# A change to a kernel

A Trainium2 kernel in Tile for eight cores. Each change is traced through the code before it is run; then its result is given, and at the end why.

## The inputs

From the reference program:

~~~python
D_MODEL = 1024
BATCH = 1
SEQ = 512
DEPTH = 1
SSM_D_INNER = 1024
SSM_HEAD_DIM = 64
SSM_HEADS = SSM_D_INNER // SSM_HEAD_DIM
SSM_GROUPS = 2
SSM_STATE = 128
SSM_CONV = 4
SSM_CHUNK = 128
SSM_XBC = SSM_D_INNER + 2 * SSM_GROUPS * SSM_STATE
SSM_NORM_EPS = 1e-5
NSA_HEADS = 16
NSA_KV_HEADS = 4
NSA_HEAD_DIM = 64
NSA_Q = NSA_HEADS * NSA_HEAD_DIM
NSA_KV = NSA_KV_HEADS * NSA_HEAD_DIM
CMP_BLOCK = 32
CMP_STRIDE = 16
CMP_HIDDEN = NSA_HEAD_DIM
SLC_BLOCK = 64
SLC_TOP_N = 16
N_LOCAL_BLOCKS = 2
FORCED_SCORE = 1e4
WINDOW = 512
SLC_Q_BLOCK = 16
WIN_Q_BLOCK = 128
ROPE_THETA = 10000.0
D_MIX = SSM_D_INNER + NSA_Q
IN_SPLITS = (SSM_D_INNER, SSM_XBC, SSM_HEADS, NSA_Q, 6 * NSA_KV, 3 * NSA_HEADS)
D_IN_PROJ = 5184
D_FF = 2816
FFN_CONV = 3
NORM_EPS = 1e-6
kernel_name = "hymba_ssd_nsa_convffn_layer"
~~~

The reference program's inputs, by name, type and shape, before any split over the cores:

~~~text
x: bfloat16 [1, 512, 1024]
norm1_g: bfloat16 [1, 1024]
w_in: bfloat16 [1, 1024, 5184]
ssm_conv_w: bfloat16 [1, 4, 1536]
ssm_conv_b: bfloat16 [1, 1536]
ssm_dt_bias: bfloat16 [1, 16]
ssm_a_log: bfloat16 [1, 16]
ssm_d: bfloat16 [1, 16]
ssm_norm_g: bfloat16 [1, 1024]
cmp_k_pos: bfloat16 [1, 32, 64]
cmp_k_w1: bfloat16 [1, 2048, 64]
cmp_k_b1: bfloat16 [1, 64]
cmp_k_w2: bfloat16 [1, 64, 64]
cmp_v_pos: bfloat16 [1, 32, 64]
cmp_v_w1: bfloat16 [1, 2048, 64]
cmp_v_b1: bfloat16 [1, 64]
cmp_v_w2: bfloat16 [1, 64, 64]
attn_norm_g: bfloat16 [1, 1024]
w_out: bfloat16 [1, 2048, 1024]
norm2_g: bfloat16 [1, 1024]
ffn_w_up: bfloat16 [1, 1024, 5632]
ffn_conv_w: bfloat16 [1, 3, 5632]
ffn_conv_b: bfloat16 [1, 5632]
ffn_w_down: bfloat16 [1, 2816, 1024]
final_norm_g: bfloat16 [1024]
~~~

## The kernel

This version passes the check below. Parts that the changes do not touch are left out, as marked.

~~~python
import contextlib
import numpy as np
import ml_dtypes
import concourse.bass as bass
from concourse import mybir
from concourse.libnrt import PhysicalAddress, get_dma_mask_from_physical, logical_to_physical_core_id
F = mybir.dt.float32
B = mybir.dt.bfloat16
ALU = mybir.AluOpType
ACTF = mybir.ActivationFunctionType
AX = mybir.AxisListType
ds = bass.ds
NEG = -1e30
def input_shard_spec():
    return {}
def _consts():
    bf = ml_dtypes.bfloat16
    i = np.arange(128)
    R = np.zeros((128, 128))
    for m in range(128):
        if m % 64 < 32:
            R[m + 32, m] = -1.0
        else:
            R[m - 32, m] = 1.0
    sel_s = np.zeros((128, 128))
    sel_w = np.zeros((128, 128))
    for m in range(128):
        sel_s[m % 64, m] = 1.0
        sel_w[64 + m % 64, m] = 1.0
    triu = (i[:, None] <= i[None, :]).astype(np.float64)
    maskT = np.where(i[:, None] <= i[None, :], 0.0, NEG)
    t = np.arange(512)
    n = np.arange(64)
    mcT = np.where((n[:, None] < 31) & (n[:, None] * 16 + 31 <= t[None, :]), 0.0, NEG)
    valid = np.ones((128, 8))
    valid[:31, :] = 0.0
    a = np.arange(64)
    e = np.eye(64)
    z = np.zeros((64, 64))
    tT = np.where(a[:, None] <= a[None, :], 0.0, NEG)
    tT[0] = NEG
    e0, r0 = e.copy(), z.copy()
    e0[0, 0] = 0.0
    r0[0] = 1.0
    tN = np.where(a[:, None] >= a[None, :], 0.0, NEG)
    tN[63] = NEG
    e63, r63 = e.copy(), z.copy()
    e63[63, 63] = 0.0
    r63[63] = 1.0
    nc_ = np.zeros((64, 128))
    nc_[np.minimum(i, 31), i] = 1.0
    grp = np.zeros((64, 128))
    grp[(i + 1) // 16, i] = 1.0
    mg = np.full((64, 128), NEG)
    for g in range(9):
        q = max(16 * g - 1, 0)
        for b in range(4):
            mg[g, b * 32:b * 32 + 32] = np.where((a[:32] < 31) & (a[:32] * 16 + 31 <= b * 128 + q), 0.0, NEG)
    half = np.concatenate([e0, r0, z, e0, tT, e63, z, r63, e63, tN, nc_, grp, mg, mcT], axis=1)
    big = np.concatenate([triu, maskT, valid], axis=1).astype(bf)
    msk = np.concatenate([half, half], axis=0).astype(bf)
    rope = np.concatenate([R, sel_s, R @ sel_s, sel_w, R @ sel_w], axis=1).astype(bf)
    inv = 1.0 / (10000.0 ** (np.arange(0, 64, 2) / 64.0))
    ang = t[None, :] * inv[:, None]
    cs = np.concatenate([np.tile(np.cos(ang), (4, 1)), np.tile(np.sin(ang), (4, 1))], axis=1).astype(bf)
    return big, cs, rope, msk
def kernel(tc, ins, outs):
    nc = tc.nc
    out = outs[0]
    PE, ACT, DVE, POOL, SP = nc.tensor, nc.scalar, nc.vector, nc.gpsimd, nc.sync
    pid = nc.partition_id()
    gid = pid // 4
    kvh = pid // 2
    bignp, csnp, ropenp, msknp = _consts()
    big_d = nc.inline_tensor(bignp, name="c_big")
    cs_d = nc.inline_tensor(csnp, name="c_cs")
    msk_d = nc.inline_tensor(msknp, name="c_msk")
    rope_d = nc.inline_tensor(ropenp, name="c_rope")
    with tc.sbuf_pool(name="sb", bufs=1) as sb, tc.psum_pool(name="psp", bufs=1) as pp, \
            tc.sbuf_pool(name="wk", bufs=2) as wk, \
            tc.manual_schedule():
        def ps1(name="ps1", dt=F, shape=None):
            return pp.tile(shape or [128, 512], dt, tag="ps1", bufs=4, name=name)
        def ps2(name="ps2", dt=F, shape=None):
            return pp.tile(shape or [128, 1024], dt, tag="ps2", bufs=2, name=name)
        def rsq(o, i_, n, e):
            ACT.activation(o, i_, ACTF.Sqrt, scale=1.0 / n, bias=epst[0:o.shape[0], e:e + 1])
            DVE.reciprocal(o, o)
        epst = sb.tile([128, 2], F, name="epst")
        DVE.memset(epst[:, 0:1], 1e-6)
        DVE.memset(epst[:, 1:2], 1e-5)
        junk = sb.tile([128, 1], F, name="junk")
        def preload(fn):
            ACT.activation(junk[:], epst[:, 0:1], fn)
        pcs = ((0, 2), (2, 4), (4, 8))
        h2A = sb.tile([128, 2, 8, 128], B, name="h2A")
        h2B = sb.tile([128, 8, 256], B, name="h2B")
        h2a = [h2A[:, 0, :, :], h2A[:, 1, :, :], h2B[:]]
        r2a = sb.tile([128, 8, 64], F, name="r2a")
        yr = [sb.tile([128, 8, 64], B, name=f"yr{i}") for i in range(2)]
        ur = [sb.tile([128, 8, 64], B, name=f"ur{i}") for i in range(3)]
        ones_b = sb.tile([128, 128], B, name="ones_b")
        DVE.memset(ones_b[:], 1.0)
        cs_ = sb.tile([128, 512], B, name="cs_")
        DVE.memset(cs_[64:128, :], 0.0)
        hs = sb.tile([128, 128], B, name="hs")
        DVE.memset(hs[:], 0.0)
        mpad = sb.tile([128, 3, 128], B, name="mpad")
        DVE.memset(mpad[:], 0.0)
        vca = sb.tile([128, 65], B, name="vca")
        DVE.memset(vca[:], 1.0)
        xpads = []
        for j in range(4):
            xp = sb.tile([128, 516], B, name=f"xpad{j}")
            DVE.memset(xp[:, 0:3], 0.0)
            xpads.append(xp)
        ident = sb.tile([128, 128], B, name="ident")
        prA = sb.tile([8, 128], B, name="prA")
        ACT.dma_start(out=prA[:], in_=ins["norm1_g"][0].rearrange("(a b) -> a b", b=128))
        prow = sb.tile([128, 128], B, name="prow")
        DVE.memset(prow[:], 0.0)
        preload(ACTF.Sqrt)
        cw = ins["ssm_conv_w"][0]
        cb = ins["ssm_conv_b"][0].unsqueeze(0)
        POOL.memset(ident[:], 0.0)
        POOL.affine_select(out=ident[:], in_=ident[:], pattern=[[-1, 128]], compare_op=ALU.not_equal, fill=1.0, base=0, channel_multiplier=1)
        POOL.dma_start(out=prow[15:16, 0:64], in_=ins["cmp_k_b1"][0].unsqueeze(0))
        POOL.dma_start(out=prow[15:16, 64:128], in_=ins["cmp_v_b1"][0].unsqueeze(0))
        POOL.dma_start(out=prow[0:4, :], in_=cw[:, ds(pid * 128, 128)])
        POOL.dma_start(out=prow[12:13, :], in_=cb[:, ds(pid * 128, 128)])
        for o_, i_ in ((prow[4:8, 0:64], cw), (prow[13:14, 0:64], cb)):
            POOL.dma_start(out=o_.rearrange("t (j c) -> t j c", j=2),
                           in_=i_[:, 1024:1536].rearrange("t (j c) -> t j c", j=2)[:, :, ds(pid * 32, 32)])
        xt4 = sb.tile([128, 4, 1024], B, name="xt4", tag="A8")
        xt = [xt4[:, i, :] for i in range(4)]
        xn4 = sb.tile([128, 4, 1024], B, name="xn4", tag="B8")
        for i in range(4):
            SP.dma_start(out=xt[i], in_=ins["x"][0, i * 128:(i + 1) * 128, :])
        wT = sb.tile([128, 8, 896], B, name="wT", tag="WT")
        wN = sb.tile([128, 8, 136], B, name="wN")
        DVE.memset(wT[:, :, 192:256], 0.0)
        win = ins["w_in"][0].rearrange("(k p) c -> p k c", p=128)
        def wload(dst, c0, off, n):
            SP.dma_start(out=dst[:, :, c0:c0 + n], in_=win[:, :, ds(off, n)])
        w2 = sb.tile([128, 192], B, name="w2")
        DVE.memset(w2[:], 0.0)
        prow2 = sb.tile([128, 128], B, name="prow2")
        DVE.memset(prow2[:], 0.0)
        pf = sb.tile([128, 352], B, name="pf")
        DVE.memset(pf[:], 0.0)
        posr = sb.tile([128, 128], B, name="posr")
        DVE.memset(posr[:], 0.0)
        fw = ins["ffn_conv_w"][0]
        fb = ins["ffn_conv_b"][0].unsqueeze(0)
        for k in (0, 4):
            SP.dma_start(out=wT[:, k:k + 4, 0:128], in_=win[:, k:k + 4, ds(pid * 128 + 1024, 128)])
        wload(wT, 128, pid * 32 + 2048, 32)
        wload(wT, 160, pid * 32 + 2304, 32)
        wload(wN, 128, pid * 2 + 2560, 2)
        wload(wN, 130, pid * 6 + 5136, 6)
        cs = sb.tile([128, 1024], B, name="cs", tag="CSY")
        SP.dma_start(out=cs[:], in_=cs_d[:, :])
        wload(wT, 512, pid * 128 + 2576, 128)
        wload(wT, 640, kvh * 64 + 3600 + 512, 64)
        wload(wT, 704, kvh * 64 + 3600 + 1024, 64)
        ropec = sb.tile([128, 640], B, name="ropec")
        SP.dma_start(out=ropec[:], in_=rope_d[:, :])
        wload(wT, 384, pid * 128, 128)
        wload(wT, 768, kvh * 64 + 3600, 64)
        wload(wT, 832, kvh * 64 + 3600 + 256, 64)
        SP.dma_start(out=w2[0:64, 0:64], in_=ins["cmp_k_w2"][0])
        wload(wN, 0, kvh * 64 + 3600 + 768, 64)
        SP.dma_start(out=w2[0:64, 64:128], in_=ins["cmp_k_w2"][0])
        wload(wN, 64, kvh * 64 + 3600 + 1280, 64)
        smallbc = sb.tile([128, 6], B, name="smallbc")
        for j, nm in enumerate(("ssm_dt_bias", "ssm_a_log", "ssm_d")):
            POOL.dma_start(out=smallbc[:, 2 * j:2 * j + 2],
                           in_=ins[nm][0].unsqueeze(0)[:, ds(pid * 2, 2)].to_broadcast([128, 2]))
        big = sb.tile([128, bignp.shape[1]], B, name="big")
        SP.dma_start(out=big[:], in_=big_d[:, :])
        msk = sb.tile([128, 1536], B, name="msk")
        SP.dma_start(out=msk[:], in_=msk_d[:, :])
        SP.dma_start(out=w2[64:128, 128:192], in_=ins["cmp_v_w2"][0])
        pg = [(ins[nm][0] if nm != "final_norm_g" else ins[nm]).rearrange("(a b) -> a b", b=128)
              for nm in ("norm2_g", "ssm_norm_g", "attn_norm_g", "final_norm_g")]
        for j in range(3):
            SP.dma_start(out=prow2[8 * j:8 * j + 8, :], in_=pg[j])
        Rm, selsI, selsR, selwI, selwR = [ropec[:, k * 128:(k + 1) * 128] for k in range(5)]
        triu, maskT = [big[:, k * 128:(k + 1) * 128] for k in range(2)]
        valid = big[:, 256:257]
        mkT = [msk[:, 0:128], msk[:, 128:256], msk[:, 256:320]]
        mkN = [msk[:, 320:448], msk[:, 448:576], msk[:, 576:640]]
        mkC = [msk[:, 640:768], msk[:, 768:896], msk[:, 896:1024]]
        mcT = msk[:, 1024:1536]
        pcA = sb.tile([128, 8], F, name="pcA")
        pwm = ps1("pwm")
        def warm(p, n):
            for _ in range(n):
                PE.matmul(p, lhsT=ones_b[:], rhs=ones_b[:], start=True, stop=True)
        warm(pwm[:, 0:128], 22)
        pt = ps2("pt", B, [128, 1024])
        PE.transpose(pt[:, 0:8], prA[:, :], ident[0:8, 0:8])
        DVE.tensor_copy(pcA[:], pt[:, 0:8])
        hT = [sb.tile([128, 4, 512], B, name=f"hT{i}") for i in range(2)]
        ss = sb.tile([128, 4], F, name="ss")
        rs = sb.tile([128, 4], F, name="rs")
        phs = [[ps1(f"php{a}{b}", B, [128, 4, 256]) for b in range(2)] for a in range(2)]
        def n1_tr(i):
            for k in range(8):
                PE.transpose(phs[i // 2][k // 4][:, k % 4, (i % 2) * 128:(i % 2) * 128 + 128], xt[i][:, k * 128:(k + 1) * 128], ident[:])
        def n1_ev(a):
            sl = slice(a * 256, (a + 1) * 256)
            for k in range(8):
                b = k // 4
                if k < 4:
                    DVE.tensor_scalar(out=hT[b][:, k % 4, sl], in0=phs[a][b][:, k % 4, :], scalar1=pcA[:, k:k + 1], scalar2=None, op0=ALU.mult)
                else:
                    ACT.activation(hT[1][:, k - 4, sl], phs[a][b][:, k % 4, :], ACTF.Copy, scale=pcA[:, k:k + 1])
        for i in range(2):
            ACT.activation(xn4[:, i, :], xt[i], ACTF.Square, accum_out=ss[:, i:i + 1])
        n1_tr(0)
        n1_tr(1)
        n1_ev(0)
        n1_tr(2)
        n1_tr(3)
        n1_ev(1)
        DVE.tensor_tensor_reduce(out=xn4[:, 2, :], in0=xt[2], in1=xt[2], scale=1.0, scalar=0.0,
                                 op0=ALU.mult, op1=ALU.add, accum_out=ss[:, 2:3])
        ACT.activation(xn4[:, 3, :], xt[3], ACTF.Square, accum_out=ss[:, 3:4])
        ACT.activation(rs[:], ss[:], ACTF.Sqrt, scale=1.0 / 1024, bias=epst[:, 0:1])
        DVE.reciprocal(rs[:], rs[:])
        rsh = sb.tile([128, 4], B, name="rsh")
        rsl = sb.tile([128, 4], B, name="rsl")
        DVE.tensor_copy(rsh[:], rs[:])
        DVE.tensor_tensor(rsl[:], rs[:], rsh[:], ALU.subtract)
        xbc = [sb.tile([128, 512], B, name=f"xbc{j}", tag=f"xbc{j}") for j in range(3)]
        opened = contextlib.ExitStack()
        cc = opened.enter_context(tc.collective(replica_groups=[list(range(8))], sems=13,
                                                shared_outs=[xbc[1][:], xbc[2][:], yr[0][:], yr[1][:], h2A[:], h2B[:], r2a[:], ur[0][:], ur[1][:], ur[2][:]]))
        fin = [h2A[:].rearrange("p j r f -> p (j r f)").rearrange("p (r f) -> p r f", f=256), h2B[:]]
        w1 = sb.tile([128, 32, 128], B, name="w1", tag="w1")
        POOL.memset(w1[0:64, :, 64:128], 0.0)
        POOL.memset(w1[64:128, :, 0:64], 0.0)
        xo = sb.tile([128, 1024], B, name="xo")
        vaug = sb.tile([128, 4, 2, 65], B, name="vaug")
        POOL.memset(vaug[:], 1.0)
        trf = sb.tile([128, 256], F, name="trf")
# ... lines 248 to 251 left out
        wo = sb.tile([128, 16, 1024], B, name="wo")
        wov = ins["w_out"][0].rearrange("(k p) c -> p k c", p=128)
        wu = sb.tile([128, 8, 2, 352], B, name="wu")
        wd = [sb.tile([128, 8, 1024], B, name=f"wd{i}", tag=("WD0", "WD1", "WT")[i]) for i in range(3)]
        wdv = ins["ffn_w_down"][0].rearrange("(r q) c -> q r c", q=352)
        def wdload(*ns, gate=True):
            for n in ns:
                i, q = n // 4, n % 4
                w = min(128, 352 - 128 * i)
                if gate:
                    DVE.memset(wd[i][0:w, 2 * q, 0:1], 0.0)
                SP.dma_start(out=wd[i][0:w, 2 * q:2 * q + 2, :], in_=wdv[128 * i:128 * i + w, 2 * q:2 * q + 2, :])
        def projT(c0, name, p=None, lo=0, hi=8, w=128):
            p = ps1(name) if p is None else p
            for k in range(lo, hi):
                PE.matmul(p[0:w, :], lhsT=wT[:, k, c0:c0 + w], rhs=hT[k // 4][:, k % 4, :], start=(k == 0), stop=(k == 7))
            return p
        cosT = sb.tile([128, 512], F, name="cosT", tag="TMT")
        sinT = sb.tile([128, 512], F, name="sinT", tag="TCE")
        def rope_in(p, nm):
            xc = sb.tile([128, 512], B, name=f"xc_{nm}", tag=f"xc_{nm}")
            xs_ = sb.tile([128, 512], B, name=f"xs_{nm}", tag=f"xs_{nm}")
            DVE.tensor_tensor(xc[:], p[:], cosT[:], ALU.mult)
            DVE.tensor_tensor(xs_[:], p[:], sinT[:], ALU.mult)
            return xc, xs_
        def rope_mm(xc, xs_, I, R, dst):
            p = ps1("rp")
            PE.matmul(p[:], lhsT=I, rhs=xc[:], start=True, stop=False)
            PE.matmul(p[:], lhsT=R, rhs=xs_[:], start=False, stop=True)
            ACT.copy(dst, p[:])
        qT = sb.tile([128, 512], B, name="qT", tag="qT")
        kd = [sb.tile([128, 512], B, name=f"kd{j}", tag=f"kd{j}") for j in range(2)]
        kvc = sb.tile([128, 544], B, name="kvc", tag="kvc")
        pc = sb.tile([128, 32], F, name="pc")
        cacc = sb.tile([128, 4, 512], F, name="cacc", tag="A8")
        cac2 = sb.tile([128, 4, 512], F, name="cac2", tag="B8")
        bcS = sb.tile([64, 512], B, name="bcS", tag="sq")
        def conv_a(j, w):
            a_, c_ = cacc[0:w, j, :], cac2[0:w, j, :]
            xp = xpads[j][0:w, :]
            ACT.activation(a_, xp[:, 3:515], ACTF.Identity, scale=pc[0:w, 4 * j + 3:4 * j + 4], bias=pc[0:w, 12 + j:13 + j])
            ACT.activation(c_, xp[:, 1:513], ACTF.Copy, scale=pc[0:w, 4 * j + 1:4 * j + 2])
        def conv_d(j, w):
            a_, c_ = cacc[0:w, j, :], cac2[0:w, j, :]
            xp = xpads[j][0:w, :]
            DVE.scalar_tensor_tensor(out=a_, in0=xp[:, 2:514], scalar=pc[0:w, 4 * j + 2:4 * j + 3], in1=a_, op0=ALU.mult, op1=ALU.add)
            DVE.scalar_tensor_tensor(out=c_, in0=xp[:, 0:512], scalar=pc[0:w, 4 * j:4 * j + 1], in1=c_, op0=ALU.mult, op1=ALU.add)
            POOL.tensor_tensor(a_, a_, c_, ALU.add)
        def conv_s(j, dst, w):
            ACT.activation(dst, cacc[0:w, j, :], ACTF.Silu)
        m_a = sb.tile([128, 3, 8], F, name="m_a")
        def padd(dst, lhs, rhs, stop):
            for h in range(2):
                hp = slice(64 * h, 64 * h + 64)
                PE.matmul(dst[h], lhsT=lhs[hp, :], rhs=rhs[hp, :], start=False, stop=stop, skip_group_check=True)
        def pshift(d, h, i, mt, stop):
            c = 64 * h + 2 * i + h
            PE.matmul(d, lhsT=ident[64 * h:64 * h + 64, c:c + 1].to_broadcast([64, 128]), rhs=mt[64 * h:64 * h + 64, :],
                      start=False, stop=stop, skip_group_check=True)
        def snat(ty, i):
            L = 128 * (i + 1)
            psn = ps2("psn", F, [128, 2, 512])
            for h in range(2):
                hp = slice(64 * h, 64 * h + 64)
                PE.matmul(psn[:, h, 0:L], lhsT=qT[hp, i * 128:(i + 1) * 128], rhs=kd[ty][hp, 0:L], start=True, stop=False, skip_group_check=True)
            for f in range(2):
                padd([psn[:, h, L - 128 + 64 * f:L - 64 + 64 * f] for h in range(2)], mkN[f], mkN[2], f == 1)
            return psn
        def snat2(i):
            L = 128 * (i + 1)
            psn = ps2("psn2", F, [128, 2, 2, 256])
            for ty in range(2):
                for h in range(2):
                    hp = slice(64 * h, 64 * h + 64)
                    PE.matmul(psn[:, h, ty, 0:L], lhsT=qT[hp, i * 128:(i + 1) * 128], rhs=kd[ty][hp, 0:L], start=(ty == 0), stop=False, skip_group_check=True)
            for ty in range(2):
                for f in range(2):
                    padd([psn[:, h, ty, L - 128 + 64 * f:L - 64 + 64 * f] for h in range(2)], mkN[f], mkN[2], ty == 1 and f == 1)
            DVE.tensor_reduce(out=m_a[:, 0:2, 2 * i:2 * i + 2].rearrange("p t h -> p h t"), in_=psn[:, :, :, 0:L], axis=AX.X, op=ALU.max)
        def smax(ty, i, psn):
            DVE.tensor_reduce(out=m_a[:, ty, 2 * i:2 * i + 2], in_=psn[:, :, 0:128 * (i + 1)], axis=AX.X, op=ALU.max)
# ... lines 333 to 342 left out
        rsT = sb.tile([128, 512], F, name="rsT", tag="TEA")
# ... lines 344 to 352 left out
        dtb = sb.tile([128, 6], F, name="dtb")
        DVE.tensor_copy(dtb[:], smallbc[:])
        dcol = sb.tile([128, 1], F, name="dcol")
        DVE.tensor_copy(dcol[0:64, :], dtb[0:64, 4:5])
        DVE.tensor_copy(dcol[64:128, :], dtb[64:128, 5:6])
        dtg = sb.tile([128, 4, 8], F, name="dtg")
        DVE.tensor_tensor(dtg[:], pnd[:], rs[:].unsqueeze(2).to_broadcast([128, 4, 8]), ALU.mult)
        dtr = sb.tile([128, 4, 2], F, name="dtr")
        DVE.tensor_tensor(dtr[:], dtg[:, :, 0:2], dtb[:, 0:2].unsqueeze(1).to_broadcast([128, 4, 2]), ALU.add)
        ddg = sb.tile([128, 128], B, name="ddg")
        DVE.tensor_scalar(out=ddg[:], in0=ident[:], scalar1=dcol[:], scalar2=None, op0=ALU.mult)
        dt_ = sb.tile([128, 4, 2], F, name="dt_")
# ... lines 365 to 370 left out
        POOL.dma_start(out=prow2[24:32, :], in_=pg[3])
# ... lines 372 to 384 left out
        sz = sb.tile([128, 512], B, name="sz", tag="sz")
        conv_s(1, bcS[:], 64)
        def arms():
            for arm in tc.SwitchCoreId([mybir.EngineType.Pool]):
                first = arm.logical - arm.logical % 8
                phys = [logical_to_physical_core_id(first + r, arm.node_id_4, trn_type="TRN2") for r in range(8)]
                yield arm.logical - first, phys, arm
        def mask(a, b):
            return get_dma_mask_from_physical(a, b)
# ... lines 394 to 412 left out
        cosC = sb.tile([128, 512], F, name="cosC", tag="Tseg")
# ... lines 414 to 421 left out
        def pnm(lo, hi):
            for i in range(lo, hi):
                for k in range(8):
                    PE.matmul(pn[:, i, :], lhsT=hT[k // 4][:, k % 4, i * 128:(i + 1) * 128], rhs=wN[:, k, 0:128], start=(k == 0), stop=(k == 7))
# ... lines 426 to 431 left out
        pc2 = sb.tile([128, 32], F, name="pc2")
# ... lines 433 to 441 left out
        pcf = sb.tile([128, 24], F, name="pcf")
        DVE.tensor_copy(pcf[:, 0:16], pt2[:, 32:48])
        DVE.tensor_copy(pcf[0:96, 16:24], pt2[0:96, 48:56])
        def fold(lo, hi, eng=None):
            for k in range(lo, hi):
                if eng is ACT:
                    ACT.activation(wo[:, k, :], wo[:, k, :], ACTF.Copy, scale=pc2[:, 8 + k:9 + k])
                else:
                    (eng or DVE).tensor_scalar(out=wo[:, k, :], in0=wo[:, k, :], scalar1=pc2[:, 8 + k:9 + k], scalar2=None, op0=ALU.mult)
        xdt = sb.tile([128, 8, 64], B, name="xdt")
        xw = sb.tile([128, 8, 64], B, name="xw")
        pxv = px[:].rearrange("p (c d) -> p c d", d=64)
        DVE.tensor_tensor(xdt[:], pxv, dt_[:].rearrange("p c h -> p (c h)").unsqueeze(2).to_broadcast([128, 8, 64]), ALU.mult)
        ah = sb.tile([128, 2], F, name="ah")
        ACT.activation(ah[:], dtb[:, 2:4], ACTF.Exp)
        ge = sb.tile([128, 4, 6], F, name="ge")
        ACT.activation(ge[:], dtg[:, :, 2:8], ACTF.Exp, scale=-1.0)
        da = sb.tile([128, 4, 2], F, name="da")
        da2 = da[:].rearrange("p c h -> p (c h)")
        DVE.scalar_tensor_tensor(out=da[:], in0=dt_[:], scalar=-1.0, in1=ah[:].unsqueeze(1).to_broadcast([128, 4, 2]), op0=ALU.mult, op1=ALU.mult)
        dah = sb.tile([128, 8], B, name="dah")
        DVE.tensor_copy(dah[:], da2)
        dal = sb.tile([128, 8], B, name="dal")
# ... lines 465 to 469 left out
        pcs_ = sb.tile([128, 512], B, name="pcs_", tag="xs_q")
        ACT.copy(pcs_[:], p[:])
        cc_ = sb.tile([128, 512], B, name="cc_", tag="cc_")
        POOL.tensor_tensor(cc_[:], pcs_[:], cosC[:], ALU.mult)
        POOL.tensor_tensor(cs_[0:64, :], pcs_[0:64, :], sinT[0:64, :], ALU.mult)
        pa = ps1("pa")
# ... lines 476 to 480 left out
        bn = sb.tile([128, 384], B, name="bn")
        ACT.copy(bn[:], pxB[:, 0:384])
        acs = sb.tile([128, 24], F, name="acs")
        DVE.tensor_scalar(out=acs[:, 0:8], in0=pa[:, 0:8], scalar1=-1.0, scalar2=None, op0=ALU.mult)
        DVE.tensor_tensor(acs[:, 8:16], pa[:, 8:16], acs[:, 0:8], ALU.add)
        DVE.tensor_copy(acs[:, 16:24], pa[:, 8:16])
        edc = sb.tile([128, 16], F, name="edc")
        ACT.activation(edc[:], acs[:, 8:24], ACTF.Exp)
        s0 = snat(0, 2); smax(0, 2, s0)
        EA = sb.tile([128, 1024], B, name="EA", tag="TEA")
        pA = []
        for q in range(2):
            pA.append(ps1(f"pA{q}"))
            for j in range(4):
                sl = slice(j * 128, (j + 1) * 128)
# ... lines 496 to 501 left out
        xwd = sb.tile([128, 8, 64], B, name="xwd", tag="xs_k")
        POOL.tensor_tensor(xwd[:, 0:4, :], xw[:, 0:4, :], edc[:, 10:14].unsqueeze(2).to_broadcast([128, 4, 64]), ALU.mult)
        POOL.tensor_tensor(xwd[:, 4:6, :], xwd[:, 0:2, :], edc[:, 12:14].unsqueeze(2).to_broadcast([128, 2, 64]), ALU.mult)
        CE = sb.tile([128, 4, 2, 128], B, name="CE", tag="CE")
# ... lines 506 to 508 left out
        seg = sb.tile([128, 1024], B, name="seg", tag="Tseg")
        for q in range(2):
            for j in range(4):
                PE.matmul(pA[q][:, j * 128:(j + 1) * 128], lhsT=ident[:], rhs=maskT, start=False, stop=(j == 3), skip_group_check=True)
            for j in range(4):
                jj = 4 * q + j
                ACT.activation(seg[:, jj * 128:(jj + 1) * 128], pA[q][:, j * 128:(j + 1) * 128], ACTF.Exp, bias=acs[:, jj:jj + 1])
        rope_mm(cc_, cs_, ident[:], Rm, kvc[:, 16:528])
        mTs = [sb.tile([128, 128], B, name=f"mTs{t}") for t in range(3)]
        def mneg(ty):
            DVE.tensor_scalar(out=mpad[:, ty, :].rearrange("p (a b) -> p a b", b=64)[:, :, 0:8],
                              in0=m_a[:, ty, :].unsqueeze(1).to_broadcast([128, 2, 8]), scalar1=-1.0, scalar2=None, op0=ALU.mult)
        def mtp(ty):
            p = ps1("pmT", B, [128, 1024])
            PE.transpose(p[:, 0:128], mpad[:, ty, :], ident[:])
            return p
        def mcp(ty, p):
            DVE.tensor_copy(mTs[ty][:], p[:, 0:128])
        smax(0, 3, s1)
        mneg(0)
        s0 = snat(1, 2)
        ph = ps1("ph")
        p_m = mtp(0)
        pcb = ps1("pcb")
        for c in range(4):
            sl = slice(c * 128, (c + 1) * 128)
            PE.matmul(pcb[:, sl], lhsT=xbc[1][:, sl], rhs=xbc[2][:, sl], start=True, stop=True)
        smax(1, 2, s0)
        mcp(0, p_m)
        s1 = snat(1, 3)
        PT = [sb.tile([128, 4, 2, 512], B, name=f"PT{ty}", tag="AB"[ty] + "8") for ty in range(2)]
        def st(ty, kt):
            q0 = kt * 128
            n = 512 - q0
            pS = ps2("pS", F, [128, 2, 512])
            for h in range(2):
                hp = slice(64 * h, 64 * h + 64)
                PE.matmul(pS[:, h, 0:n], lhsT=kd[ty][hp, q0:q0 + 128], rhs=qT[hp, q0:512], start=True, stop=False, skip_group_check=True)
            for f in range(2):
                padd([pS[:, h, 64 * f:64 * f + 64] for h in range(2)], mkT[f], mkT[2], False)
            for i in range(kt, 4):
                for h in range(2):
                    pshift(pS[:, h, (i - kt) * 128:(i - kt + 1) * 128], h, i, mTs[ty], i == 3)
            ACT.activation(PT[ty][:, kt, :, q0:512], pS[:, :, 0:n], ACTF.Exp, scale=0.125)
        st(0, 0)
        MT = sb.tile([128, 4, 2, 128], B, name="MT", tag="TMT")
        DVE.tensor_tensor(MT[:, 0:2], seg[:, 0:512].rearrange("p (c h l) -> p c h l", c=2, h=2),
                          pcb[:, 0:256].rearrange("p (c l) -> p c l", c=2).unsqueeze(2).to_broadcast([128, 2, 2, 128]), ALU.mult)
        smax(1, 3, s1)
        mneg(1)
        for j in range(32):
            lo, hi = (-1, 31) if j < 16 else (0, 32)
            PE.matmul(ph[:, 1 + lo:1 + hi], lhsT=w1[:, j, :], rhs=kvc[:, 16 + 16 * lo + j:16 + 16 * hi + j - 15:16],
                      start=(j == 0), stop=(j == 31), skip_group_check=True)
        p_m = mtp(1)
        hb = sb.tile([128, 1], F, name="hb")
        DVE.tensor_scalar(out=hb[:], in0=ph[:, 0:1], scalar1=ph[:, 32:33], scalar2=pc[:, 15:16], op0=ALU.add, op1=ALU.add)
        hu = sb.tile([128, 31], F, name="hu")
        DVE.tensor_scalar(out=hu[:], in0=ph[:, 1:32], scalar1=hb[:], scalar2=None, op0=ALU.add)
        he = sb.tile([128, 31], F, name="he")
        ACT.activation(he[:], hu[:], ACTF.Exp, scale=-1.0)
        mcp(1, p_m)
        st(0, 1)
        pst = ps1("pst")
        for c in range(3):
            for b in range(c + 1):
                src = (xw, xwd, xwd)[c - b]
                o = 2 * b + (0, 0, 4)[c - b]
                PE.matmul(pst[:, c * 128:(c + 1) * 128], lhsT=bn[:, b * 128:(b + 1) * 128],
                          rhs=src[:, o:o + 2, :].rearrange("p h d -> p (h d)"), start=(b == 0), stop=(b == c))
        DVE.tensor_scalar(out=he[:], in0=he[:], scalar1=1.0, scalar2=None, op0=ALU.add)
        DVE.reciprocal(he[:], he[:])
        DVE.tensor_tensor(hs[:, 0:31], hu[:], he[:], ALU.mult)
        DVE.tensor_tensor(MT[:, 2:4], seg[:, 512:1024].rearrange("p (c h l) -> p c h l", c=2, h=2),
                          pcb[:, 256:512].rearrange("p (c l) -> p c l", c=2).unsqueeze(2).to_broadcast([128, 2, 2, 128]), ALU.mult)
        st(0, 2)
        pk2 = ps1("pk2")
        PE.matmul(pk2[:, 0:128], lhsT=w2[:, 0:128], rhs=hs[:], start=True, stop=True)
        PE.matmul(pk2[:, 128:192], lhsT=hs[:], rhs=w2[:, 128:192], start=True, stop=True)
        kcT = sb.tile([128, 128], B, name="kcT")
        DVE.tensor_copy(kcT[:], pk2[:, 0:128])
        prv = sb.tile([128, 3, 128], B, name="prv")
        ACT.copy(prv[:].rearrange("p c d -> p (c d)"), pst[:, 0:384])
        st(0, 3)
        pz = [ps1(f"pcn{h}", F, [128, 128]) for h in range(2)]
        for i in range(4):
            for h in range(2):
                hp = slice(64 * h, 64 * h + 64)
                PE.matmul(pz[h][:, i * 32:(i + 1) * 32], lhsT=qT[hp, i * 128:(i + 1) * 128], rhs=kcT[hp, 0:32], start=(i == 0), stop=False, skip_group_check=True)
        padd([pz[h][:] for h in range(2)], mkC[1], mkC[2], True)
        for h in range(2):
            DVE.tensor_reduce(out=m_a[:, 2, :].rearrange("p (i h) -> p h i", h=2)[:, h, :],
                              in_=pz[h][:].rearrange("p (i n) -> p i n", n=32), axis=AX.X, op=ALU.max)
        mneg(2)
        ACT.copy(vca[:, 0:64], pk2[:, 128:192])
        st(1, 0)
        st(1, 1)
        p_m = mtp(2)
        fold(11, 12)
        mcp(2, p_m)
        fold(10, 11)
        py = ps1("py")
        PE.matmul(py[:], lhsT=ddg[:], rhs=xbc[0][:], start=True, stop=False, skip_group_check=True)
        for c in range(4):
            for h in range(2):
                o_ = py[64 * h:64 * h + 64, c * 128:(c + 1) * 128]
                PE.matmul(o_, lhsT=xdt[:, 2 * c + h, :], rhs=MT[:, c, h, :], start=False, stop=(c == 0), skip_group_check=True)
                if c > 0:
                    PE.matmul(o_, lhsT=prv[:, c - 1, h * 64:h * 64 + 64], rhs=CE[:, c, h, :], start=False, stop=True, skip_group_check=True)
        ysend = [sb.tile([128, 8, 64], B, name=f"ysend{b}") for b in range(2)]
        DVE.tensor_tensor(ysend[0][:], py[:].rearrange("p (s t) -> p s t", t=64), sz[:].rearrange("p (s t) -> p s t", t=64), ALU.mult)
        DVE.memset(wu[:, 0, 1, 0:1], 0.0)
        SP.dma_start(out=wu[:, :, 1, :], in_=wuv[:, :, ds(pid * 352 + 2816, 352)])
        wdload(0, 1, 2)
        dfc = sb.tile([128, 3, 128], B, name="dfc", tag="DC")
        dgf = sb.tile([128, 8, 128], B, name="dgf")
        with contextlib.ExitStack() as done:
            done.push(opened.pop_all())
            def xchg(k, o, i_, **kw):
                inc = cc.remote_dma_broadcast_einops(o, i_, remote_sem=cc.sems[k], **kw)
                cc.wait_inc(cc.sems[k], inc, acquire=[o])
            xchg(0, yr[0][:], ysend[0][:], rearrange="R p S f -> S p R f")
            gate = sb.tile([128, 4, 2, 3], F, name="gate")
            gv = gate[:].rearrange("p i h t -> p i (h t)")
            DVE.tensor_scalar(out=gv, in0=ge[:], scalar1=1.0, scalar2=None, op0=ALU.add)
            DVE.reciprocal(gv, gv)
            vld = sb.tile([128, 1], F, name="vld")
            DVE.tensor_copy(vld[:], valid)
            for h in range(2):
                DVE.tensor_scalar(out=gate[:, 0, h, 0:1], in0=gate[:, 0, h, 0:1], scalar1=vld[:], scalar2=None, op0=ALU.mult)
            fold(9, 10)
            fold(13, 14)
            sq = sb.tile([128, 8, 64], B, name="sq", tag="sq")
            DVE.tensor_tensor(sq[:], yr[0][:], yr[0][:], ALU.mult)
            PTc = sb.tile([128, 2, 512], B, name="PTc")
            pS = ps2("pSc", F, [128, 2, 512])
            for h in range(2):
                hp = slice(64 * h, 64 * h + 64)
                PE.matmul(pS[:, h, :], lhsT=kcT[hp, :], rhs=qT[hp, :], start=True, stop=False, skip_group_check=True)
            padd([pS[:, h, :] for h in range(2)], mkC[0], mcT, False)
            for i in range(4):
                for h in range(2):
                    pshift(pS[:, h, i * 128:(i + 1) * 128], h, i, mTs[2], i == 3)
            ACT.activation(PTc[:], pS[:], ACTF.Exp, scale=0.125)
            def pva(i):
                po = ps1("po", F, [128, 512])
                pv_ = po[:, 0:390].rearrange("p (h t d) -> p h t d", h=2, t=3)
                isl = slice(i * 128, (i + 1) * 128)
                for h in range(2):
                    for ty in range(2):
                        for kt in range(i + 1):
                            PE.matmul(pv_[:, h, 1 + ty, :], lhsT=PT[ty][:, kt, h, isl], rhs=vaug[:, kt, ty, :], start=(kt == 0), stop=(kt == i))
                return po, pv_
            def pvc(i, p):
                for h in range(2):
                    PE.matmul(p[1][:, h, 0, :], lhsT=PTc[:, h, i * 128:(i + 1) * 128], rhs=vca[:], start=True, stop=True)
                return p
            def pvm(i):
                return pvc(i, pva(i))
            def pvd(*its):
                cf, tm = [], []
                for i, (po, pv_) in its:
                    cf.append(wk.tile([128, 2, 3], F, name="coef"))
                    DVE.reciprocal(cf[-1][:], pv_[:, :, :, 64])
                for (i, _), c in zip(its, cf):
                    DVE.tensor_tensor(c[:], gate[:, i, :, :], c[:], ALU.mult)
                for (i, (po, pv_)), c in zip(its, cf):
                    tm.append(wk.tile([128, 3, 2, 64], B, name="tmpo"))
                    DVE.tensor_tensor(tm[-1][:].rearrange("p t h d -> p h t d"), pv_[:, :, :, 0:64],
                                      c[:].unsqueeze(3).to_broadcast([128, 2, 3, 64]), ALU.mult)
                return tm
            def po2(i, po, tmp):
                for ty in range(3):
                    PE.matmul(po[:, 0:128], lhsT=tmp[:, ty, :, :].rearrange("p h d -> p (h d)"), rhs=ident[:], start=(ty == 0), stop=(ty == 2))
                ACT.copy(ysend[1][:, 2 * i:2 * i + 2, :], po[:, 0:128].rearrange("p (s t) -> p s t", t=64))
            yg = sb.tile([128, 8, 64], B, name="yg")
            ygn = [sb.tile([128, 4, 64], B, name=f"ygn{g}") for g in range(2)]
            rr = sb.tile([128, 3, 64], F, name="rr")
            p0 = pva(0)
            p1 = pva(1)
            st(1, 2)
            POOL.tensor_tensor(yg[:], yr[0][:], pc2[:, 8:16].unsqueeze(2).to_broadcast([128, 8, 64]), ALU.mult)
            pvc(0, p0)
            (t0,) = pvd((0, p0))
            pvc(1, p1)
            st(1, 3)
            preload(ACTF.Sqrt)
            pxa = ps2("pxa", F, [128, 2, 512])
            pxv_ = pxa[:, 0, :].rearrange("p (m t) -> p m t", t=64)
            for m in range(8):
                PE.matmul(pxv_[:, m, :], lhsT=xo[:, m * 128:(m + 1) * 128], rhs=ident[:, 0:64], start=(m == 0), stop=False, skip_group_check=True)
            pqv = pxa[:, 1, 0:128]
            p2 = pvm(2)
            p3 = pvm(3)
            def ygm(g, eng):
                eng.tensor_tensor(ygn[g][:], yg[:, 4 * g:4 * g + 4, :], rr[:, g, :].unsqueeze(1).to_broadcast([128, 4, 64]), ALU.mult)
            def smm(g, lo, hi):
                for m in range(lo, hi):
                    for r in range(4):
                        PE.matmul(pxv_[:, m, :], lhsT=wo[:, 4 * g + r, m * 128:(m + 1) * 128], rhs=ygn[g][:, r, :], start=False, stop=(g == 1 and m == 7 and r == 3), skip_group_check=True)
            (t1,) = pvd((1, p1))
            for g in range(2):
                for k in range(4):
                    PE.matmul(pqv[:, g * 64:(g + 1) * 64], lhsT=ones_b[:], rhs=sq[:, 4 * g + k, :], start=(k == 0), stop=(k == 3))
            ACT.activation(rr[:, 0:2, :], pqv.rearrange("p (g t) -> p g t", g=2), ACTF.Sqrt, scale=1.0 / 512, bias=epst[:, 1:2])
            po2(0, p0[0], t0)
            po2(1, p1[0], t1)
            DVE.reciprocal(rr[:, 0, :], rr[:, 0, :])
            t2, t3 = pvd((2, p2), (3, p3))
            ygm(0, POOL)
            warm(pxa[:, 1, 256:384], 9)
            smm(0, 0, 2)
            po2(2, p2[0], t2)
            smm(0, 2, 4)
            po2(3, p3[0], t3)
            smm(0, 4, 8)
            xchg(1, yr[1][:], ysend[1][:], rearrange="R p S f -> S p R f")
            fold(15, 16, ACT)
            for t in range(3):
                POOL.tensor_scalar(out=dfc[0:96, t, 0:96], in0=ident[0:96, 0:96], scalar1=pcf[0:96, 20 + t:21 + t], scalar2=None, op0=ALU.mult)
            DVE.reciprocal(rr[:, 1, :], rr[:, 1, :])
            ygm(1, DVE)
            fold(12, 13)
            fold(14, 15)
            wdload(3, 4)
            smm(1, 0, 8)
            sqn = sb.tile([128, 8, 64], B, name="sqn")
            DVE.tensor_tensor(sqn[:], yr[1][:], yr[1][:], ALU.mult)
            pqn = ps1("pqn", F, [128, 64])[:]
            pxb = [ps1(f"pxb{j}", F, [128, b - a, 64]) for j, (a, b) in enumerate(pcs)]
            at = [(j, a, b) for j, (a, b) in enumerate(pcs) for _ in range(a, b)]
            x1 = sb.tile([128, 8, 64], F, name="x1", tag="TMT")
            h2s = [sb.tile([128, b - a, 64], B, name=f"h2s{j}") for j, (a, b) in enumerate(pcs)]
            sq2 = sb.tile([128, 512], B, name="sq2", tag="cc_")
            def omm(m):
                j, a, b = at[m]
                for r in range(8):
                    PE.matmul(pxb[j][:, m - a, :], lhsT=wo[:, 8 + r, m * 128:(m + 1) * 128], rhs=yr[1][:, r, :],
                              start=(m == a and r == 0), stop=(m == b - 1 and r == 7), skip_group_check=True)
            omm(0)
            omm(1)
            for k in range(8):
                PE.matmul(pqn, lhsT=ones_b[:], rhs=sqn[:, k, :], start=(k == 0), stop=(k == 7))
            rsq(rr[:, 2, :], pqn, 1024, 0)
            for m in range(2, 8):
                omm(m)
            for j, (a, b) in enumerate(pcs):
                xh = x1[:, a:b, :]
                DVE.tensor_tensor(xh, pxb[j][:], rr[:, 2, :].unsqueeze(1).to_broadcast([128, b - a, 64]), ALU.mult)
                DVE.tensor_tensor(h2s[j][:], xh, pxv_[:, a:b, :], ALU.add)
                xchg(2 + j, h2a[j], h2s[j][:].rearrange("p m t -> p (m t)"), repeat="R p f -> S p R f")
                if j == 0:
                    for k in (6, 7):
                        ACT.activation(wu[:, k, :, :], wu[:, k, :, :], ACTF.Copy, scale=pc2[:, k:k + 1])
                ACT.activation(sq2[:, 64 * a:64 * b], h2s[j][:].rearrange("p m t -> p (m t)"), ACTF.Square)
            wdload(5)
            def wfold(lo, hi):
                for k in range(lo, hi):
                    DVE.tensor_scalar(out=wu[:, k, :, :], in0=wu[:, k, :, :], scalar1=pc2[:, k:k + 1], scalar2=None, op0=ALU.mult)
            wfold(0, 4)
            pq2 = ps1("pq2", F, [128, 64])
            pwt = ps1("pwt")
            pwm = pwt[:, 0:128]
            warm(pwm, 8)
            for m in range(8):
                if m in (2, 4):
                    warm(pwm, 5)
                PE.matmul(pq2[:], lhsT=ones_b[:], rhs=sq2[:, m * 64:(m + 1) * 64], start=(m == 0), stop=(m == 7))
            warm(pwm, 10)
            r2 = sb.tile([128, 64], F, name="r2")
            rsq(r2[:], pq2[:], 1024, 0)
            wfold(4, 6)
            DVE.tensor_tensor(x1[:], x1[:], pxv_, ALU.add)
            preload(ACTF.Silu)
            xchg(5, r2a[:], r2[:], repeat="R p f -> S p R f")
            wdload(8)
            for m in range(8):
                POOL.tensor_scalar(out=dgf[:, m, :], in0=ident[:], scalar1=pc2[:, 24 + m:25 + m], scalar2=None, op0=ALU.mult)
            h2v = [h2a[j].rearrange("p r (k t) -> p r k t", t=64) for j in range(3)]
            r2v = r2a[:].rearrange("p r t -> p (r t)")
            us = [sb.tile([128, 512], B, name=f"us{i}", tag=("xc_q", "xs_q", "xc_k")[i]) for i in range(3)]
            DVE.memset(us[2][96:128, :], 0.0)
            upad = [xp[:, 1:515] for xp in xpads]
            pups = {}
            def up(i, j, lo=0, hi=8):
                w = min(128, 352 - 128 * i)
                if lo == 0:
                    pups[i, j] = ps1("pup")
                p = pups[i, j]
                for k in range(lo, hi):
                    n, a, b = at[k]
                    PE.matmul(p[0:w, :], lhsT=wu[:, k, j, 128 * i:128 * i + w], rhs=h2v[n][:, :, k - a, :], start=(k == 0), stop=(k == 7))
            def uev(i, j, u_):
                w = min(128, 352 - 128 * i)
                DVE.tensor_tensor(u_[0:w, 2:514], pups[i, j][0:w, :], r2v[0:w, :], ALU.mult)
            def glu(i, g_, v_, bias):
                w = min(128, 352 - 128 * i)
                sg = sb.tile([128, 512], B, name=f"sg{i}", tag=("qT", "kd0", "kd1")[i])
                ACT.activation(sg[0:w, :], g_, ACTF.Silu, bias=bias)
                return sg
            def vc_a(i, j, u_):
                w = min(128, 352 - 128 * i)
                c = [pcf[0:w, i * 8 + j * 4 + t:i * 8 + j * 4 + t + 1] for t in range(4)]
                ta, tb, td = [sb.tile([128, 512], B, name=f"ct{i}{j}{n}", tag=g) for n, g in enumerate((("xbc0", "sz", "sq"), ("kvc", "cc_", "xs_k"))[j])]
                ACT.activation(ta[0:w, :], u_[0:w, 2:514], ACTF.Identity, scale=c[2], bias=c[3])
                ACT.activation(tb[0:w, :], u_[0:w, 1:513], ACTF.Copy, scale=c[1])
                DVE.tensor_scalar(out=td[0:w, :], in0=u_[0:w, 0:512], scalar1=c[0], scalar2=None, op0=ALU.mult)
                return ta, tb, td, w
            def vc_d(t):
                ta, tb, td, w = t
                DVE.tensor_tensor(td[0:w, :], td[0:w, :], ta[0:w, :], ALU.add)
                DVE.tensor_tensor(td[0:w, :], td[0:w, :], tb[0:w, :], ALU.add)
                return td[0:w, :]
            def usend(i):
                xchg(6 + i, ur[i][:], us[i][:].rearrange("p (s t) -> p s t", t=64), rearrange="R p S f -> S p R f")
            def pconv(n, i, u_):
                w = min(128, 352 - 128 * i)
                p2 = ps1("pfc")
                for t in range(3):
                    PE.matmul(p2[0:w, :], lhsT=dfc[0:w, n * 3 + t, 0:w], rhs=u_[0:w, t:t + 512], start=(t == 0), stop=(t == 2))
                return p2
            def vcomb(i, v, sg):
                DVE.tensor_tensor(us[i][:], v, sg[:], ALU.mult)
                usend(i)
            def comb(i, p2, sg):
                w = min(128, 352 - 128 * i)
                DVE.scalar_tensor_tensor(out=us[i][0:w, :], in0=p2[0:w, :], scalar=pcf[0:w, i * 8 + 7:i * 8 + 8],
                                         in1=sg[0:w, :], op0=ALU.add, op1=ALU.mult)
                usend(i)
            for a, b in ((0, 2), (2, 4)):
                up(0, 0, a, b)
                up(0, 1, a, b)
            up(0, 0, 4, 8)
            uev(0, 0, upad[0])
            wdload(6, 7)
            t0 = vc_a(0, 0, upad[0])
            up(0, 1, 4, 8)
            uev(0, 1, upad[1])
            t1 = vc_a(0, 1, upad[1])
            sg = glu(0, vc_d(t0), None, 0.0)
            up(1, 0)
            uev(1, 0, upad[2])
            t0 = vc_a(1, 0, upad[2])
            vcomb(0, vc_d(t1), sg)
            wdload(9, 10)
            up(1, 1)
            uev(1, 1, upad[3])
            t1 = vc_a(1, 1, upad[3])
            sg = glu(1, vc_d(t0), None, 0.0)
            up(2, 0)
            uev(2, 0, upad[0])
            vcomb(1, vc_d(t1), sg)
            wdload(11)
            t0 = vc_a(2, 0, upad[0])
            up(2, 1)
            uev(2, 1, upad[1])
            sg = glu(2, vc_d(t0), None, 0.0)
            pd = [ps2(f"pd{h}", F, [128, 16, 64]) for h in range(2)]
            def down(i, lo, hi):
                w = min(128, 352 - 128 * i)
                for m in range(lo, hi):
                    for r in range(8):
                        PE.matmul(pd[m // 4][:, m % 4, :], lhsT=wd[i][0:w, r, m * 128:(m + 1) * 128], rhs=ur[i][0:w, r, :],
                                  start=(i == 0 and m % 4 == 0 and r == 0), stop=(i == 2 and r == 7), skip_group_check=True)
            down(0, 0, 4)
            p2 = pconv(0, 2, upad[1])
            down(0, 4, 8)
            comb(2, p2, sg)
            preload(ACTF.Sqrt)
            down(1, 0, 8)
            down(2, 0, 8)
            x2 = [sb.tile([128, 4, 64], B, name=f"x2{h}") for h in range(2)]
            sq3 = [sb.tile([128, 4, 64], B, name=f"sq3{h}") for h in range(2)]
            for h in range(2):
                DVE.tensor_tensor(x2[h][:], pd[h][:, 0:4, :], x1[:, 4 * h:4 * h + 4, :], ALU.add)
                ACT.activation(sq3[h][:], x2[h][:], ACTF.Square)
            pf3 = ps1("pf3", F, [128, 1])
            pout = [ps1(f"pout{j}", F, [128, 256]) for j in range(2)]
            for h in range(2):
                for m in range(4):
                    PE.matmul(pout[m // 2][64 * h:64 * h + 64, (m % 2) * 128:(m % 2) * 128 + 128], lhsT=x2[h][:, m, :], rhs=dgf[:, 4 * h + m, :], start=True, stop=True)
# ... lines 890 to 893 left out
            r3 = sb.tile([128, 1], F, name="r3")
            rsq(r3[:], pf3[:], 1024, 0)
            osb = [sb.tile([128, 256], B, name=f"osb{j}") for j in range(2)]
# ... lines 897 to 915 left out
~~~

## The check

Each version is built for the chip and then run in the instruction-level simulator with its race detector on. The run must end, and the outputs must be finite and agree with the reference within bounds. A version can fail by a data race, a semaphore race, a deadlock, NaN or inf, wrong values, a read of memory that it has not written, or a refusal by the build. The simulator fills memory that was never written with NaN and refuses most reads of bytes that still belong to an earlier tile. Tile gives a tile its slot at its first write; tiles of one tag take their slots in the order in which the code first writes them, while other ready work may be reordered; a deadlock over slots is found when the kernel is built.

## Change 1, to the kernel above

~~~diff
--- before.py
+++ after.py
@@ -668,12 +668,12 @@
             def pvd(*its):
                 cf, tm = [], []
                 for i, (po, pv_) in its:
-                    cf.append(wk.tile([128, 2, 3], F, name="coef"))
+                    cf.append(sb.tile([128, 2, 3], F, name=f"coef{i}"))
                     DVE.reciprocal(cf[-1][:], pv_[:, :, :, 64])
                 for (i, _), c in zip(its, cf):
                     DVE.tensor_tensor(c[:], gate[:, i, :, :], c[:], ALU.mult)
                 for (i, (po, pv_)), c in zip(its, cf):
-                    tm.append(wk.tile([128, 3, 2, 64], B, name="tmpo"))
+                    tm.append(sb.tile([128, 3, 2, 64], B, name=f"tmpo{i}"))
                     DVE.tensor_tensor(tm[-1][:].rearrange("p t h d -> p h t d"), pv_[:, :, :, 0:64],
                                       c[:].unsqueeze(3).to_broadcast([128, 2, 3, 64]), ALU.mult)
                 return tm
@@ -712,21 +712,20 @@
                     PE.matmul(pqv[:, g * 64:(g + 1) * 64], lhsT=ones_b[:], rhs=sq[:, 4 * g + k, :], start=(k == 0), stop=(k == 3))
             ACT.activation(rr[:, 0:2, :], pqv.rearrange("p (g t) -> p g t", g=2), ACTF.Sqrt, scale=1.0 / 512, bias=epst[:, 1:2])
             po2(0, p0[0], t0)
+            t2, t3 = pvd((2, p2), (3, p3))
             po2(1, p1[0], t1)
-            DVE.reciprocal(rr[:, 0, :], rr[:, 0, :])
-            t2, t3 = pvd((2, p2), (3, p3))
-            ygm(0, POOL)
-            warm(pxa[:, 1, 256:384], 9)
-            smm(0, 0, 2)
+            warm(pxa[:, 1, 256:384], 5)
             po2(2, p2[0], t2)
-            smm(0, 2, 4)
             po2(3, p3[0], t3)
-            smm(0, 4, 8)
             xchg(1, yr[1][:], ysend[1][:], rearrange="R p S f -> S p R f")
             fold(15, 16, ACT)
             for t in range(3):
                 POOL.tensor_scalar(out=dfc[0:96, t, 0:96], in0=ident[0:96, 0:96], scalar1=pcf[0:96, 20 + t:21 + t], scalar2=None, op0=ALU.mult)
-            DVE.reciprocal(rr[:, 1, :], rr[:, 1, :])
+            for g in range(2):
+                DVE.reciprocal(rr[:, g, :], rr[:, g, :])
+                if g == 0:
+                    ygm(0, DVE)
+                    smm(0, 0, 8)
             ygm(1, DVE)
             fold(12, 13)
             fold(14, 15)
~~~

### Trace

1. The diff in order.
 - `pvd`, first loop: `coef` moves from pool `wk` (`bufs=2`, one tag) to pool `sb` (`bufs=1`) under names `coef0`..`coef3`; [128,2,3] fp32, 24 bytes per partition.
 - `pvd`, third loop: `tmpo` moves likewise to `tmpo0`..`tmpo3`; [128,3,2,64] bf16, 768 bytes.
 - `pvd((2, p2), (3, p3))` moves ahead of `po2(1, ...)`. It reads the `ps1` tiles p2 and p3 and `gate`.
 - The early reciprocal of `rr[:, 0, :]` and `ygm(0, POOL)` go away.
 - `warm(pxa[:, 1, 256:384], 9)` becomes 5 matmuls, in the second bank of `pxa`.
 - The three `smm(0, ...)` pieces between and after the `po2` calls go away.
 - After `xchg(1, ...)`, `fold(15, 16, ACT)` and the `dfc` loop, a loop over g does both reciprocals, with `ygm(0, DVE)` and `smm(0, 0, 8)` at g=0.

2. Tile names and slots. `pvd` is called as `pvd((0, p0))`, `pvd((1, p1))` and `pvd((2, p2), (3, p3))`, so i takes 0, 1, 2, 3 once each. Eight distinct tags result, each with one tile and one slot, so no tile waits for an earlier release. Could a name collide with a printed `sb` name? None begins with `coef` or `tmpo`. Each `coef` is fully written by `DVE.reciprocal(cf[-1][:], pv_[:, :, :, 64])` before `c` is multiplied. For `tmpo`, the output view [p,h,t,d] covers 2·3·64 = 384 elements, the whole tile. Nothing unwritten is read; the same objects return in `tm`, so t0..t3 keep their meaning.

3. Space. Before: 2·(24+768) = 1584 bytes in `wk`, before padding. After: 4·(24+768) = 3168 bytes in `sb`, while the printed part of `wk` drops to nothing. The growth is about 1.6 KB plus small padding. The total cannot be formed, since several tiles sit in left-out lines. Large printed tiles (`wo` 32 KiB, three `wd` slots 48 KiB, `wu` 11 KiB, A8 and B8 8 KiB each, `hT` 8 KiB, `w1` 8 KiB) leave the printed sum near 200 KiB at a rough count, against about 208 KiB usable by the Trainium skill's SBUF page. This remains a small open risk, not a finding.

4. `pvd` for 2 and 3 ahead of `po2(1)`. Does it read PSUM that is not yet complete? `p2 = pvm(2)` and `p3 = pvm(3)` are issued on PE before the pqv matmuls; each fills all six groups (types 1 and 2 by `pva`, type 0 by `pvc`). DVE reads them under tracked dependences. `gate` was written before. On DVE the order is now t1's work, then t2 and t3's; t1 precedes in both versions, so `po2(1, p1[0], t1)` needs only earlier DVE work. No cycle appears.

5. The `po2` writes. `po2(i)` writes `po[:, 0:128]` over the region `pvd` read, and ACT then copies it to `ysend[1][:, 2*i:2*i+2, :]`. For i=2 the matmul must follow the DVE read of p2 by `pvd`, and also needs t2, produced by the last of those reads: one dependence closes both. For i=3 the same holds. `start=(ty == 0)` clears bits of that bank only, where nothing is still accumulating. `ysend[1]` gets columns 0:2, 2:4, 4:6 and 6:8, all eight, before `xchg(1, ...)` in program order. p0..p3 fill the four `ps1` slots. The next `ps1` tile, `pqn`, is first written after all the `po2` calls, so slot release waits on the ACT copies, which depend on nothing later.

6. The warm matmuls. `warm` writes `pxa[:, 1, 256:384]` with `start=True`, clearing has_written over that 2 KiB bank. Does that harm `pqv` at `pxa[:, 1, 0:128]`? Its groups have stopped, only bits are cleared and not data, and ACT reads `pqv` into `rr` before. A PE write against that ACT read in one bank would be a collision, but both are accesses to the same tile and same-bank pairs of two engines are serialised. The open accumulation in `pxv_` is `pxa[:, 0, :]`, 512 fp32 = 2048 bytes, exactly the other bank. The zero region is one bank by the Trainium skill's PSUM page, so the partial sums of `xo` survive. Going from 9 to 5 changes only timing.

7. `ygm(0, DVE)`. It reads `yg[:, 0:4, :]`, `rr[:, 0, :]` broadcast, and writes `ygn[0]`. Who writes them? `yg` by `POOL.tensor_tensor` well before, now a Pool to DVE dependence. That line reads all eight r of `yr[0]`, itself acquired by `xchg(0)`. `rr[:, 0:2, :]` is written by ACT Sqrt, and the g=0 reciprocal runs just before `ygm(0)` on DVE. The Trainium skill's Vector page warns that DVE's DRAIN does not make a same-engine read-after-write safe; the waits here are generated from tracked accesses. Operands are SBUF, bf16 by fp32 to bf16, all starting at partition 0: legal, no different quadrants. At g=1 only the reciprocal of `rr[:, 1, :]` runs, disjoint from `rr[:, 0, :]`; then `ygm(1, DVE)` follows. No slice is inverted twice, and the old separate reciprocals are both gone.

8. `smm(0, 0, 8)`. It runs m=0..7, r=0..3, with lhsT `wo[:, r, m*128:...]` and `start=False`. The old pieces were 0:2, 2:4 and 4:8: the same 32 matmuls once each. The stop condition is only true at g=1, m=7, r=3. Bits of `pxv_` were set by the `xo` matmuls, whose first has start at m=0, so sums add. `smm(1, 0, 8)` follows later on PE, keeping the stop last. Does a later reader see incomplete data? `pxv_` is next read by DVE in the `h2s` loop, after `smm(1)`. The DVE folds (12, 13, 14) and ACT's fold 15 touch `wo` rows 12..15, while `smm` reads rows 0..7.

9. A deadlock question across cores: `xchg(1)` is now issued before PE does `smm(0)`. Does `smm(0)` need `yr[1]`? It needs only `ygn[0]` and `wo`. What `xchg(1)` needs, `ysend[1]`, comes from ACT after `po2(3)`, with PE and DVE work earlier in their queues. `ygm(0)` has left the Pool queue, and the Pool work it reads, `yg`, comes before the exchange, whichever engine carries its wait. Semaphore index 1 and its increment are unchanged; sender and receiver are the same on all eight cores. The readers of `yr[1]`, `sqn` and `omm`, still follow the acquire.

10. Python scope: the new `g` loop variable is read only inside its own loop; later code does not use it. `rr`, `ygn` and `smm` are defined earlier.

11. Weighing. No step ends in a certain fault. The riskiest new access is DVE's read of Pool-written `yg` with the freshly inverted `rr[:, 0, :]`, closed by tracked dependences and the in-order g=0 sequence. The remaining doubt is the small space growth that cannot be totalled. The forecast is that the version passes.

Verdict before the run: it passes the check (chance of passing: 88 in 100).

### Result

The version was refused by the build.

~~~text
ValueError: Not enough space for pool "sb" with 208.21875 kb per partition, max_allocated=0 in MemoryType.SB. There was 207.8740234375 kb per partition left
Pool allocated at kernel.py:88
~~~

## Trying a fix

The message says that pool "sb" needs 208.21875 kb per partition where 207.8740234375 kb was left, 0.3447265625 kb too much. The line `tm.append(sb.tile([128, 3, 2, 64], B, name=f"tmpo{i}"))` makes four own slots of 768 bytes, and the `coef{i}` line four of 24 bytes, 32 padded: 3200 bytes, or 3.125 kb, new to "sb". The repair has to free at least 353 bytes and should leave room for anything that left-out lines may still hold in `wk`. Going back to two rotating `tmpo` slots would make t3 wait for `po2(1)`, now issued later. Instead t0, t1 and t2 can take the slots of `seg`, `CE` and `xwd`, of 2048, 2048 and 1024 bytes, whose last readers (MT products, `py`, `pst`) all precede `pvd`.

~~~diff
--- before.py
+++ after.py
@@ -674,5 +674,5 @@
                     DVE.tensor_tensor(c[:], gate[:, i, :, :], c[:], ALU.mult)
                 for (i, (po, pv_)), c in zip(its, cf):
-                    tm.append(sb.tile([128, 3, 2, 64], B, name=f"tmpo{i}"))
+                    tm.append(sb.tile([128, 3, 2, 64], B, name=f"tmpo{i}", tag=("Tseg", "CE", "xs_k", "tmpo3")[i]))
                     DVE.tensor_tensor(tm[-1][:].rearrange("p t h d -> p h t d"), pv_[:, :, :, 0:64],
                                       c[:].unsqueeze(3).to_broadcast([128, 2, 3, 64]), ALU.mult)
~~~

Three slots of 768 bytes go, so "sb" falls to 205.96875 kb and about 1.9 kb stays free. Each reused slot has finished readers earlier in the code, and `ct01`'s third tile on `xs_k` comes after `po2(2)`, so no wait should point forward. Remaining risks are a fault that the refusal hid, such as the now possibly empty `wk` or the new `po2` order; these weigh little. Chance of passing: 88 in 100.

The patched version passed the check.

The run confirms that the build accepts the smaller `sb` pool and that the check passes; the patched version was not run on a chip. The patch cures the fault for the check. `coef0` to `coef3` and the new `po2` order stay. It gives up own slots for t0, t1 and t2: these now follow the readers of `seg`, `CE` and `xwd`, and the next `xs_k` tile follows `po2(2)`.

## Why change 1 failed

In SBUF, a `bufs=1` pool whose tiles pass no `bufs=` or `offset=` of their own costs one slot for each tag, as large as the tag's largest tile and padded to 32 bytes, even when lifetimes never meet. Tags are shared only where the code names them alike. Before the change `tmpo` and `coef` each rotated through two `wk` slots, 1600 bytes; with 210016 in `sb` the printed tiles of the two pools took 211616 bytes, under the 212863 bytes that the message gives as left.

On a chip. The build refuses this version, so no program exists and nothing reaches a chip.

The trace in hindsight. Step 3 went wrong. It said "The total cannot be formed, since several tiles sit in left-out lines" and put the printed sum "near 200 KiB at a rough count". The printed tiles come to 210016 bytes, 205.1 KiB, before the change and 213216 after it. The second figure equals the requested size exactly, so the left-out lines add no further slot to `sb`.

The limit the step itself cited, 208 KiB or 212992 bytes, is already exceeded by 224 bytes. The rough count listed only large tiles and skipped many smaller ones, such as `xpads`, `h2A`, `h2B`, `ur`, `msk` and `PTc`. The growth was stated before padding, with "small padding" left uncounted. Step 3 left this as a small open risk, and step 11 weighed it as minor.

Step 5 called `pqn` the next `ps1` tile. By first write that tile is the first `pxb` tile, which `omm(0)` writes before `pqn`; it also comes after all the `po2` calls, so the conclusion of the step stands.

Step 9 left open which engine carries the exchange's wait. `cc.wait_inc` by default only declares the count and itself holds no engine; later accesses to the acquired buffer wait.

To carry over. When tiles move from a rotating pool to per-name slots in a nearly full memory, add up every tag of every pool, at its largest tile with 32-byte rounding times its `bufs`, before calling the growth small.
